# A change to a kernel

A Trainium2 kernel in raw Bass. Each change is traced through the code before it is run; then its result is given, and at the end why.

## The inputs

From the reference program:

~~~python
D_MODEL = 1024
BATCH = 1
SEQ = 512
DEPTH = 1
CONV_DIM = D_MODEL
CONV_KERNEL = 31
SSM_EXPAND = 2
SSM_DIM = SSM_EXPAND * D_MODEL
SSM_HEAD_DIM = 64
SSM_HEADS = SSM_DIM // SSM_HEAD_DIM
SSM_GROUPS = 4
SSM_STATE = 128
SSM_CONV = 4
SSM_CHUNK = 128
SSM_BC = 2 * SSM_GROUPS * SSM_STATE
FFN_DIM = 2816
FFN_CONV = 3
DN_ALPHA = (2 * DEPTH) ** 0.25
DN_BETA = (8 * DEPTH) ** -0.25
LN_EPS = 1e-5
RMS_EPS = 1e-5
IN_SIZES = (2 * CONV_DIM, SSM_DIM, SSM_DIM + SSM_BC, SSM_HEADS, D_MODEL, D_MODEL)
IN_DIM = sum(IN_SIZES)
DEPTH_2 = 2
N_META = 16
MIX_WIDTH = D_MODEL
ATTN_WIDTH = MIX_WIDTH // 2
CONV_WIDTH = MIX_WIDTH - ATTN_WIDTH
HEAD_DIM = 64
N_Q_HEADS = ATTN_WIDTH // HEAD_DIM
N_KV_HEADS = 2
GROUP = N_Q_HEADS // N_KV_HEADS
KV_WIDTH = N_KV_HEADS * HEAD_DIM
CONV_GROUPS = 8
CONV_K = 3
WINDOW = 128
BLOCK = 128
LEAD_PAD = BLOCK - N_META
ROPE_THETA = 500000.0
ROT_DIM = HEAD_DIM // 4
D_FF = 4 * D_MODEL
IN_WIDTH = ATTN_WIDTH + 2 * KV_WIDTH + 3 * CONV_WIDTH
def setup_inputs(seed=0):
    out = dict(first_inputs(seed))
    for name, value in second_inputs(seed + 1).items():
        if name != "x":
            out[name + "_2"] = value
    return out
def setup_inputs(seed=0):
    import zlib
    import numpy as np
    out = dict(_drawn_inputs(seed))
    spreads = {}
    factors = {'conv_dw_b': 4.177,
     'conv_ln_g': 3.74,
     'conv_ln_b': 7.72,
     'ssm_conv_b': 6.191,
     'ssm_d': 6.994,
     'ssm_norm_w': 3.715,
     'ffn_dw_b': 6.411,
     'sinks_2': 8.0}
    for name, (base, spread) in spreads.items():
        noise = np.random.default_rng([zlib.crc32(name.encode()), seed]).standard_normal(out[name].shape)
        drawn = base * np.exp(spread * noise) if base else spread * noise
        out[name] = __import__('jax').numpy.asarray(drawn.astype(out[name].dtype))
    for name, factor in factors.items():
        out[name] = (out[name] * factor).astype(out[name].dtype)
    return out
~~~

## The kernel

This version passes the check below. Parts that the changes do not touch are left out, as marked.

~~~python
import math
from contextlib import ExitStack
import numpy as np
import concourse.bass as bass
from concourse import mybir
F32 = mybir.dt.float32
F32R = mybir.dt.float32r
ALU = mybir.AluOpType
ACT = mybir.ActivationFunctionType
AX_X = mybir.AxisListType.X
P = 128
D = 1024
KD = D // P
T = 512
SSM = 2 * D
HEADS, HEAD_P = SSM // 64, 64
GROUPS, STATE, CHUNK = 4, 128, 128
CHUNKS = T // CHUNK
# ... lines 19 to 32 left out
X_PARTS = 4
DT_AT = 6
META = 16
L = T + META
# ... lines 37 to 45 left out
ROT, THETA = 16, 500000.0
NEG = -1.0e30
UNIT = 16 * P
# ... lines 49 to 70 left out
WORK, _ = make_plan(True)
# ... lines 72 to 79 left out
SOURCE = _source()
# ... lines 81 to 93 left out
NCOLS = _place_cols()
# ... lines 95 to 98 left out
def build(nc, xT, metaT, wstream, cols_d, heads_d, const1_d, const2_d, acs_d, outT):
    ctx = ExitStack()
    with ctx:
        sems = {}
        def sem(name):
            sems[name] = ctx.enter_context(nc.semaphore(name))
            return sems[name]
# ... lines 106 to 110 left out
        const1 = fixed("const1", N1)
        cols = fixed("cols", NCOLS + 8)
        scrap = iter(8 * [cols[:, NCOLS + j:NCOLS + j + 1] for j in range(8)])
        raw = [fixed(f"raw{s}", UNIT) for s in range(2)]
        whi = [fixed(f"whi{s}", UNIT, F32R) for s in range(2)]
        wlo = [fixed(f"wlo{s}", UNIT, F32R) for s in range(2)]
        ahi = fixed("ahi", KD * L, F32R)
        alo = fixed("alo", KD * L, F32R)
        mu, std, rstd = (nc.alloc_sbuf_tensor_at(name, [P, L], F32, offset=top[0] + 4 * L * j)
# ... lines 120 to 125 left out
        TB = 4 * T
        H0 = (R_END - R - 4 * KD * L) // 256 * 256
        x_in = at("x_in", 32 * TB, KD * T)
# ... lines 129 to 142 left out
        dtt = [at(f"dtt{s}", ssd0 + s * TB, T, parts=32) for s in range(8)]
        heads = at("heads", ssd0 + 31 * TB, 8, parts=32)
        yn_lo = at("yn_lo", 0, XT * T, F32R)
        yn_hi = at("yn_hi", 16 * TB, XT * T, F32R)
        VW = T + TAPS - 1
# ... lines 148 to 151 left out
        t0 = ssd0 + 16 * TB
        sumsq = [std, rstd, at("sumsq2", t0, T), at("sumsq3", t0 + TB, T)]
        rst = at("rst", t0, T)
        ring = [at(f"ring{s}", t0 + s * TB, T) for s in range(2)]
        ysq = [at(f"ysq{s}", t0 + (4 + s) * TB, T) for s in range(2)]
        ysq4 = [at(f"ysq4{s}", ssd0 + b * TB, T) for s, b in enumerate((4, 5, 6, 11))]
# ... lines 158 to 163 stand in the diff
        gb = at("gb", ssd0 + 8 * TB, KD * T)
        ga = at("ga", 8 * TB, KD * T)
        chi = at("chi", 16 * TB, KD * T, F32R)
        clo = at("clo", 0, KD * T, F32R)
        mixhi = at("mixhi", 24 * TB, KD * T, F32R)
        mixlo = at("mixlo", v0, KD * T, F32R)
# ... lines 170 to 211 left out
        PS = ctx.enter_context(nc.psum_tensor("PS", [P, 8 * 512], F32))
        def bank(b, n=512, off=0, parts=P):
            return PS[0:parts, b * 512 + off:b * 512 + off + n]
        def wide(b):
            return PS[:, b * 512:(b + 2) * 512].rearrange("p (a c) -> p a c", a=2)[:, :, 0:HALF]
        class Span:
# ... lines 218 to 222 left out
            def half(self, t, k, h, stride=L):
                c = k * stride + self.first * (stride == L) + h * self.n // 2
                return t[:, c:c + self.n // 2]
            def cols(self, t, h):
                return t[:, h * self.n // 2:(h + 1) * self.n // 2]
            def fit(self, ap):
                return split2(ap) if self.parts == 2 else ap
            def psum(self, b):
                return wide(b) if self.parts == 2 else bank(b)
            def tile(self, slot, m):
                return self.psum((slot * 2 + m) * self.parts)
        every = Span(True)
        def split_banks(stage, span, u):
            if span.parts == 2:
# ... lines 237 to 247 left out
            return (1,) if b == 0 else (0, 1)
        def split2(ap):
            return ap.rearrange("p (a c) -> p a c", a=2)
        def col(name, k):
            a = COLS[name][0]
# ... lines 253 to 263 stand in the diff
        unit_done, tile0_done = sem("unit_done"), sem("tile0_done")
        psum_free = [sem(f"psum_free{s}") for s in range(2)]
        out_done = sem("out_done")
        turn = {"pool": sem("turn_pool")}
        class Counter:
            def __init__(self, s, base=0):
                self.sem, self.base = s, base
        def norm_sems(name, what="pe act dve hi lo"):
            return {a: sem(f"{name}_{a}") for a in what.split()}
        def after(eng, counter, value):
            eng.wait_ge(counter.sem, value + counter.base)
        n_in, n_conv, n_1, n_2 = ({a: Counter(s) for a, s in norm_sems(name).items()}
# ... lines 276 to 288 left out
        xin_ok, vout_ok = sem("xin_ok"), sem("vout_ok")
# ... lines 290 to 319 left out
        def square_read(n, k):
            return (n is n_2) * (KD - 2) + max(k, 1)
        def centred(k, pe_odd):
            return k + 1 + (0 if pe_odd else max(k - 1, 0))
        def summed(pe_odd):
            return KD + (0 if pe_odd else KD)
# ... lines 326 to 335 left out
                eng.sem_inc(turn[who])
        def units(stage, body, first=0, end=None):
            for u in range(first, stage.n if end is None else end):
                body(u // 2, u % 2)
        @block.sync
        def _(sp):
# ... lines 342 to 352 stand in the diff
            with sp.Fori((WORK["gate_b"].u0 + 1) // 2, UNITS // 2) as i:
                for s in range(2):
                    sp.wait_ge(lo_ready, 2 * i + s - 1)
                    sp.dma_start(raw[s][:, :], wstream[bass.ds(2 * i + s, 1)].rearrange("a p n -> (a p) n")
                                 ).then_inc(raw_in[s], 16)
            for u in range(UNITS // 2 * 2, UNITS):
                sp.wait_ge(lo_ready, u - 1)
                sp.dma_start(raw[u % 2][:, :], wstream[u]).then_inc(raw_in[u % 2], 16)
            last = span_of(LAYERS - 1)
            for h in range(2):
                for k in range(KD):
                    after(sp, layers[-1]["n_mpost"]["dve"], h * KD + k + 1)
                    sp.dma_start(outT[:, k, h * T // 2:(h + 1) * T // 2], last.half(hres, k, h)).then_inc(out_done, 16)
            sp.wait_ge(out_done, 32 * KD)
        @block.gpsimd
        def _(pool):
            def low(u):
                pool.wait_ge(hi_ready, u + 1)
# ... lines 371 to 376 stand in the diff
                    hold(pool, zs_ok, 2 * g + (j // 2 + 1), "pool")
                    t = cut(xbc, g * (GP * T) + j * T, T)
                    nc.gpsimd.tensor_tensor(t, t, zs[j][:, :], ALU.mult).then_inc(yg_ok, 1)
                for j in range(GP):
                    gated(j)
            def add_squares(n, span):
                a = acc2[:, 0:span.n]
                for k in range(1, KD):
                    after(pool, n["sq"], k + 1)
                    nc.gpsimd.drain()
                    nc.gpsimd.tensor_tensor(a, sq3[0][:, 0:span.n] if k == 1 else a, sq3[k % 2][:, 0:span.n], ALU.add
# ... lines 388 to 392 left out
        def _(pe):
            def passes(out, w, blk, hi, lo, first, last):
                wh, wl = (t[:, blk * P:(blk + 1) * P] for t in w)
                n = len(out)
                for o, h in zip(out, hi):
                    nc.tensor.matmul(o, wh, h, start=first, stop=False)
                for o, h in zip(out, lo):
# ... lines 400 to 403 left out
            def claim(stage, i, s):
                hold(pe, lo_ready, stage.u0 + s + 1 + 2 * i, "pe")
                hold(pe, psum_free[stage.slot(s)], stage.used(i, s), "pe")
            def tile(stage, hi, lo, width, parts, s, m, ks, base=None, stride=None, first=0):
                slot = stage.slot(s)
                base = slot * 2 * parts if base is None else base
                out = [bank(base + m * parts + h, width) for h in range(parts)]
                for k in ks:
                    cs = [k * (stride or width * parts) + first + h * width for h in range(parts)]
                    mm = passes(out, w2[slot], m * stage.nk + k, [hi[:, c:c + width] for c in cs],
                                [lo[:, c:c + width] for c in cs], k == 0, k == stage.nk - 1)
                if ks[-1] == stage.nk - 1:
                    mm.then_inc(tile0_done if m < stage.nm - 1 else unit_done, 1)
# ... lines 417 to 467 left out
            def spin(turns, b=7):
                for _ in range(turns):
                    nc.tensor.matmul(bank(b, 128, 384), ident, ones, start=True, stop=True)
            def first_mean(n, ready, b):
                pe.wait_ge(ready, FIRST)
                nc.tensor.matmul(bank(b), ones, acc1[:, :], start=True, stop=True).then_inc(n["pe"].sem, 1)
            def shifted_sums(n, ready, src, sums):
# ... lines 475 to 477 left out
                chunk_sums(src[:, (KD - 1) * T:KD * T], False, True, 7).then_inc(n["pe"].sem, 1)
# ... lines 479 to 481 left out
                chunk_sums(sq1[(KD - 1) % 2], False, True, 6).then_inc(n["pe"].sem, 1)
# ... lines 483 to 488 left out
            def shifted_rows(n, ready, src, sums):
                spin(3, 5)
                shifted_sums(n, ready, src, sums)
                spread_row(n, REST, mu, 4)
                spin(4, 5)
                spread_row(n, RECIP, rstd, 5)
            def mean(n, ready):
                pe.wait_ge(ready, KD)
                nc.tensor.matmul(bank(4), ones, acc1[:, :], start=True, stop=True).then_inc(n["pe"].sem, 1)
            def chunk_sums(squares, first, last, b=6):
                for c in range(CHUNKS):
                    mm = nc.tensor.matmul(PS[32 * c:32 * c + 32, b * 512:b * 512 + P], ones[:, 0:32],
                                          squares[:, c * P:(c + 1) * P], start=first, stop=last)
                return mm
            def variance(n, pe_odd=True):
                if pe_odd:
                    spin(5)
                    for k in range(KD):
                        after(pe, n["act"], k + 1)
                        chunk_sums(sq1[k % 2], k == 0, k == KD - 1).then_inc(n["pe"].sem, 1)
                else:
                    after(pe, n["dve"], summed(False))
                    chunk_sums(acc1, True, True).then_inc(n["pe"].sem, 1)
            def spread(n, pe_odd=True):
                after(pe, n["dve"], summed(pe_odd) + 1)
                for c in range(CHUNKS):
                    row = ident[:, 32 * c:32 * c + 1].to_broadcast([P, P])
                    mm = nc.tensor.matmul(bank(5, P, c * P), row, rstd[:, 0:P], start=True, stop=True)
                mm.then_inc(n["pe"].sem, 1)
            def normed(n):
                return lambda k: after(pe, n["lo"], k + 1)
            def sum_squares(n, nk, b, span=every):
                after(pe, n["acc"], nk)
                w = span.width
                for h in range(span.parts):
                    mm = nc.tensor.matmul(bank(b + h, w), ones, acc2[:, h * w:(h + 1) * w], start=True, stop=True)
                mm.then_inc(n["pe"].sem, 1)
            def linear2(stage, hi, lo, span, *args, **more):
                linear(stage, hi, lo, span.width, span.parts, *args, **more)
            def sum_half(n, h, count, b, span):
                after(pe, n["acc"], count)
                nc.tensor.matmul(bank(b, span.n // 2), ones, span.cols(acc2, h), start=True, stop=True
                                 ).then_inc(n["pe"].sem, 1)
            def first_units(stage, w, n, span, amid):
                for h in range(2):
                    orders = [(k, (0, 1)) for k in range(KD)] if h == 0 and w[1] is not w2[stage.slot(1)] else [
                        (k, (u,)) for u in range(2) for k in range(KD)]
                    for step, (k, us) in enumerate(orders):
                        after(pe, n["lo"], h * KD + k + 1)
                        for u in us:
                            if h == 0 and k == 0:
                                pe.wait_ge(lo_ready, stage.u0 + u + 1)
                            for m in range(2):
                                half_tile(stage, w[u], u, m, h, [k], ahi, alo, span, L,
                                          (unit_done if m else tile0_done) if h and k == KD - 1 else None)
                        if h == 0 and step == amid[0]:
                            amid[1]()
            def unscaled_rest(n, stage, span, end=None):
                slot = stage.slot(1)
                def sums():
                    pe.wait_ge(psum_free[slot], stage.used(0, 1) + 1)
                    sum_squares(n, KD, (slot * 2 + 1) * span.parts, span)
                amid = {2: sums}
                if end is None:
                    amid[3] = lambda: after(pe, n["std"], 1)
                linear2(stage, ahi, alo, span, None, 0, None, amid, end, stride=L, first=span.first, begun=2)
            def unscaled(n, stage, span=every, end=None):
                slot = stage.slot(0)
                def sums():
                    pe.wait_ge(psum_free[slot], stage.used(0, 0) + 1)
                    sum_squares(n, KD, (slot * 2 + 1) * span.parts, span)
                linear2(stage, ahi, alo, span, normed(n), 4, {1: sums}, {2: lambda: after(pe, n["std"], 1)}, end,
                        stride=L, first=span.first)
# ... lines 562 to 580 stand in the diff
                for j, t in enumerate((dtt[6], dtt[5])):
                    for c in range(CHUNKS):
                        mm = nc.tensor.transpose(bank(4, 32, j * 128 + c * 32), t[0:32, c * P:(c + 1) * P],
                                                 const1[0:32, 0:32])
                mm.then_inc(dt_ps, 1)
            def chunk_ends():
                pe.wait_ge(dt_tok, 1)
                nc.tensor.matmul(bank(5, 128), last_row, tok[:, 0:128], start=True, stop=True).then_inc(end_ps, 1)
            linear(WORK["xbc"], ahi, alo, T, hooks={DT_AT - 1: dt_tokens, DT_AT + 1: chunk_ends})
            pe.wait_ge(ends_ok, 1)
            def gate_unit(m):
                if m == 0:
                    claim(WORK["gate_b"], 0, 0)
                tile(WORK["gate_b"], ahi, alo, T, 1, 0, m, range(KD), 4 + 2 * WORK["gate_b"].slot(0))
            stage = WORK["z_glu"]
            for g in range(GROUPS):
                def z_glu(u, m):
                    if m == 0:
                        claim(stage, 2 * g + u // 2, u % 2)
                    tile(stage, ahi, alo, T, 1, u % 2, m, range(KD), 4 + 2 * stage.slot(u % 2))
                def x_transposes(j):
                    hold(pe, x_ok, g * GP + (j + 1), "pe")
                    hold(pe, xdt_ok, g * GP + max(j - 1, 0), "pe")
                    for c in range(CHUNKS):
# ... lines 605 to 683 left out
            def group_scales():
                pe.wait_ge(ss_rec, 1)
                for g in range(GROUPS):
                    r = slice(32 * g, 32 * g + 1)
                    nc.tensor.matmul(bank(4 + g), ones[r, :], rst[r, :], start=True, stop=True).then_inc(ss_bc, 1)
# ... lines 689 to 707 left out
            for i in range(KD // 2):
                for t in range(2):
                    hold(pe, psum_free[0], (stage.u0 + 1) // 2 + 2 * i + (t - 1), "pe")
                    for s in range(2):
# ... lines 712 to 721 left out
                        mm.then_inc(unit_done, 1)
            shifted_rows(n_2, r2_ok, res2, sums_2)
            spin(11, 6)
            for l, y in enumerate(layers):
# ... lines 726 to 736 left out
                def part(u, m, ks=range(KD)):
                    if m == 0 and ks[0] == 0:
                        i, s = (u - 1) // 2, (u - 1) % 2
                        pe.wait_ge(lo_ready, stage.u0 + u + 1)
# ... lines 741 to 752 left out
                pe.wait_ge(const2_in, 16 * (l + 1))
# ... lines 754 to 843 left out
                for h in range(2):
                    for u in (2, 3):
# ... lines 846 to 848 left out
                        for m in range(2):
                            half_tile(stage, w2[slot], u, m, h, range(KD), ahi, alo, span, L,
                                      (unit_done if m else tile0_done) if h else layer_sems["half_done"])
# ... lines 852 to 857 left out
                for h in range(2):
                    if h:
                        linear2(WORK[f"up{h}_{l}"], ahi, alo, span, stride=L, first=span.first)
# ... lines 861 to 864 left out
                sums_at = stage.slot(0) * 4 + 2 if span.parts == 2 else 1
                for h in range(2):
                    for u in (KD - 2, KD - 1):
                        slot = stage.slot(u % 2)
                        if h == 0:
                            claim(stage, u // 2, u % 2)
                        for ks in (range(FFH // 2), range(FFH // 2, FFH)):
                            half_tile(stage, w2[slot], u, 0, h, ks, f2hi, f2lo, span, span.n,
                                      (unit_done if h else layer_sems["half_done"]) if ks[0] else None)
                            if h and u == KD - 2 and ks[0] == 0:
                                sum_half(y["n_mpost"], 0, KD, sums_at, span)
                if l + 1 == LAYERS:
                    sum_half(y["n_mpost"], 1, KD + 2, sums_at + 2, span)
        @block.scalar
        def _(act):
# ... lines 880 to 888 stand in the diff
                    return
                slot = stage.slot(s)
                hold(act, unit_done, stage.u0 + s + 1 + 2 * i, "act")
                hold(act, raw_in[slot], 16 * i + 16 * ((stage.u0 + s) // 2 + 2), "act")
                nc.scalar.activation(whi[slot][:, :], raw[slot][:, :], ACT.Copy).then_inc(hi_ready, 1)
            def evacuate(stage, body, first=0, end=None):
# ... lines 895 to 897 left out
                units(stage, unit, first, end)
            def ln_squares(n, src, beside=None, pe_odd=True):
                for k in range(KD):
                    if beside and k in beside:
                        beside[k]()
                    after(act, n["dve"], centred(k, pe_odd))
                    if pe_odd and k > 1:
                        after(act, n["pe"], k)
                    nc.scalar.activation(sq1[k % 2][:, :], src[:, k * T:(k + 1) * T], ACT.Square).then_inc(n["act"].sem, 1)
            def ln_std(n, pe_odd=True):
                after(act, n["pe"], 1 + KD if pe_odd else 2)
                nc.scalar.activation(std[:, 0:P], bank(6, P), ACT.Sqrt, bias=col("eps5", 0), scale=1.0 / D
                                     ).then_inc(n["act"].sem, 1)
            def carried(n, dst, tiles=range(FIRST, KD)):
                for k in tiles:
                    c = slice(k * T, (k + 1) * T)
                    nc.scalar.activation(dst[:, c], alo[:, c].bitcast(F32), ACT.Copy, scale=ALPHA).then_inc(n["hi"].sem, 1)
            def shifted_square(n, src, k):
# ... lines 916 to 918 left out
                nc.scalar.activation(sq1[k % 2][:, :], src[:, k * T:(k + 1) * T], ACT.Square).then_inc(n["act"].sem, 1)
# ... lines 920 to 923 left out
            def shifted_copies(n):
                after(act, n["pe"], 5)
                nc.scalar.activation(rstd[:, 0:T], bank(5), ACT.Copy).then_inc(n["act"].sem, 1)
                after(act, n["dve"], OFF)
                nc.scalar.activation(mu[:, 0:T], bank(4), ACT.Copy).then_inc(n["act"].sem, 1)
            def ln_out(n, src, g, b, func, dst, hi, tiles=range(KD), pe_odd=True, count=None):
                for k in tiles:
                    after(act, n["dve"], (summed(pe_odd) + 1 if count is None else count) + k + 1)
                    nc.scalar.activation(dst(k), src[:, k * T:(k + 1) * T], func, bias=col(b, k), scale=col(g, k))
                    if hi is not None:
                        drain()
                        nc.scalar.activation(hi[:, k * T:(k + 1) * T], dst(k), ACT.Copy).then_inc(n["hi"].sem, 1)
# ... lines 936 to 938 left out
            def split_spare(j, u):
                act.wait_ge(raw_in[u % 2], 16 * (u // 2 + 1))
                nc.scalar.activation(wx[j][0][:, :], raw[u % 2][:, :], ACT.Copy).then_inc(hi_ready, 1)
            def split_unit(u, done):
                act.wait_ge(unit_done, done)
                act.wait_ge(raw_in[u % 2], 16 * (u // 2 + 1))
                nc.scalar.activation(whi[u % 2][:, :], raw[u % 2][:, :], ACT.Copy).then_inc(hi_ready, 1)
            def square_half(n, q, h, src, span):
                after(act, n["acc"], q - 1)
                nc.scalar.activation(span.cols(sq3[q % 2], h), src, ACT.Square).then_inc(n["sq"].sem, 1)
            def root_half(n, nk, h, b, span):
                after(act, n["pe"], h + 1)
                nc.scalar.activation(span.cols(std, h), bank(b, span.n // 2), ACT.Sqrt, bias=col("eps6", 0),
                                     scale=1.0 / (nk * P)).then_inc(n["std"].sem, 1)
            def fold_half(post, n, g, k, h, span):
                after(act, post["dve"], h * KD + k + 1)
                nc.scalar.activation(span.half(ahi, k, h), span.half(hres, k, h), ACT.Copy, scale=col(g, k)
                                     ).then_inc(n["hi"].sem, 1)
            def square(n, k, src, span=every):
# ... lines 958 to 960 left out
                nc.scalar.activation(dst if src.shape == dst.shape else split2(dst), src, ACT.Square).then_inc(n["sq"].sem, 1)
            def root(n, nk, b, span=every):
                after(act, n["pe"], 1)
                nc.scalar.activation(span.fit(std[:, 0:span.n]), span.psum(b), ACT.Sqrt, bias=col("eps6", 0),
                                     scale=1.0 / (nk * P)).then_inc(n["std"].sem, 1)
            def fold(n, g, k, span=every):
# ... lines 967 to 976 stand in the diff
            nc.scalar.activation(dtt[0][:, :], bank(0, parts=32), ACT.Identity, bias=heads[:, 0:1]
                                 ).then_inc(psum_free[0], 1)
            stage = WORK["glu0"]
            split_next(stage, 0, 0)
            nc.scalar.activation(sig[0][:, 0:T], bank(2 * stage.slot(0) + 1), ACT.Sigmoid).then_inc(sig_ok, 1)
            def dt_exponential():
                drain()
                nc.scalar.activation(dtt[1][:, :], dtt[0][:, :], ACT.Abs)
                nc.scalar.activation(heads[:, 2:3], heads[:, 1:2], ACT.Exp)
# ... lines 986 to 1007 left out
            nc.scalar.activation(tok[:, :], bank(4, 256), ACT.Copy).then_inc(dt_tok, 1)
# ... lines 1009 to 1017 left out
            def x_copy(g, j):
                nc.scalar.activation(x_slot[j % 2][:, :], cut(xbc, g * (GP * T) + j * T, T), ACT.Copy).then_inc(x_ok, 1)
            def group_start(g):
                nc.scalar.activation(b_slot[:, :], cut(xbc, g * T + BT0 * T, T), ACT.Copy).then_inc(b_ok, 1)
# ... lines 1022 to 1032 left out
            for g in range(GROUPS):
# ... lines 1034 to 1073 left out
                def bt_copy():
                    hold(act, bt_ps, g + 1, "act")
                    hold(act, st_ps, g, "act")
                    nc.scalar.activation(bt_sb[:, 0:384], bank(2, 384), ACT.Copy).then_inc(bt_ok, 1)
# ... lines 1078 to 1106 left out
            for s in range(2):
                act.wait_ge(acs_in[s], 16 * (HEADS // 2 + 1))
# ... lines 1109 to 1136 left out
            def ssm_out_unit(i, s, slot):
                hold(act, ring_used, 2 * i, "act")
                nc.scalar.activation(ring[s][:, :], bank(2 * slot), ACT.Copy).then_inc(psum_free[slot], 1)
# ... lines 1140 to 1154 left out
            def mix_unit(i, s, slot):
                for m in range(2):
                    hold(act, mix_ok, 4 * i + (2 * s + m + 1), "act")
                    c = 2048 * i + (2 * s + m) * T
                    nc.scalar.activation(cut(mixhi, c, T), cut(gb, c, T), ACT.Copy).then_inc(mixhi_ok, 1)
# ... lines 1160 to 1172 left out
            def up_unit(i, s, slot):
# ... lines 1174 to 1181 left out
                nc.scalar.activation(cut(fhi, 2 * T * i + s * T, T), fg[s][1][:, :], ACT.Copy).then_inc(fhi_ok, 1)
# ... lines 1183 to 1185 left out
            act.dma_start(hres[:, :].rearrange("p (k t) -> p k t", k=KD)[:, :, 0:META], metaT).then_inc(meta_in, 16)
# ... lines 1187 to 1197 left out
            act.wait_ge(meta_in, 16)
# ... lines 1199 to 1201 left out
            for l, y in enumerate(layers):
                after(act, y["pad_ok"], 1)
                act.dma_start(const2[:, :], const2_d).then_inc(const2_in, 16)
# ... lines 1205 to 1207 left out
                for u in range(3):
# ... lines 1209 to 1212 left out
                    act.wait_ge(unit_done, stage.u0 + u + 1)
# ... lines 1214 to 1287 left out
                for k in range(4):
                    nc.scalar.activation(span.of(ahi, k), span.of(ya, k), ACT.Copy
                                         ).then_inc(y["n_attn"]["hi"].sem, 1)
                for k in range(4):
                    after(act, y["n_conv"]["dve"], k + 1)
                    nc.scalar.activation(ahi[:, (4 + k) * L:(5 + k) * L], nv[k % 2][:, :], ACT.Copy
                                         ).then_inc(y["n_conv"]["hi"].sem, 1)
# ... lines 1295 to 1301 left out
                def out_half(u, h, m):
# ... lines 1303 to 1306 left out
                    else:
                        act.wait_ge(unit_done, stage.u0 + u + 1)
                    src = bank(split_banks(stage, span, u) + 2 * m + h, span.n // 2)
# ... lines 1310 to 1339 left out
                W = span.n
                for h in range(2):
# ... lines 1342 to 1354 left out
                    def first_relus(s):
                        act.wait_ge(unit_done, stage.u0 + s + 1)
                        for m in range(2):
                            rows = rl[2 * s + m][:, 0:W]
# ... lines 1359 to 1401 left out
                sums_1 = sums_at + (1 if span.parts == 2 else 2)
# ... lines 1403 to 1414 left out
                root_half(y["n_mpost"], KD, 1, sums_1, span)
# ... lines 1416 to 1420 left out
        def _(dve):
            drain = nc.vector.drain
            v = nc.vector
            def low(s, n, after_pool=None):
                hold(dve, hi_ready, n + 1, "dve")
                if after_pool is not None:
                    dve.wait_ge(lo_ready, after_pool)
                v.tensor_tensor(wlo[s][:, :], raw[s][:, :], whi[s][:, :].bitcast(F32), ALU.subtract
                                ).then_inc(lo_ready, 1)
            def low_at(u, after_pool=False):
                low(u % 2, u, u if after_pool else None)
            def low_next(stage, i, s):
# ... lines 1433 to 1439 stand in the diff
                        t = src[:, k * T:(k + 1) * T]
                        v.scalar_tensor_tensor(t, bank(4), -1.0 / D, t, ALU.mult, ALU.add).then_inc(n["dve"].sem, 1)
                    if k == 1 and not pe_odd:
                        after(dve, n["act"], 1)
                        v.tensor_copy(acc1[:, :], sq1[0][:, :]).then_inc(n["dve"].sem, 1)
                    elif k > 1 and not pe_odd:
                        after(dve, n["act"], k)
                        drain()
                        v.tensor_tensor(acc1[:, :], acc1[:, :], sq1[(k - 1) % 2][:, :], ALU.add).then_inc(n["dve"].sem, 1)
                for u in units:
# ... lines 1450 to 1460 stand in the diff
                    after(dve, n["hi"], k + 1)
                    c = slice(k * T, (k + 1) * T)
# ... lines 1463 to 1469 stand in the diff
                        act_low(k - 2)
                if hi is not None:
                    act_low(KD - 2)
                    act_low(KD - 1)
            def shift(n, src, k, b):
                t = src[:, k * T:(k + 1) * T]
                return v.scalar_tensor_tensor(t, bank(b), -1.0 / (FIRST * P), t, ALU.mult, ALU.add)
            def carry(n, src, ks):
                for k in ks:
                    after(dve, n["hi"], k - FIRST + 1)
                    t, c = src[:, k * T:(k + 1) * T], slice(k * T, (k + 1) * T)
                    v.scalar_tensor_tensor(t, ahi[:, c].bitcast(F32), ALPHA, t, ALU.mult, ALU.add)
            def shifts(n, src, b):
                after(dve, n["pe"], 1)
                drain()
                for k in (FIRST, FIRST + 1, *range(FIRST), *range(FIRST + 2, KD)):
                    o = shift(n, src, k, b)
# ... lines 1487 to 1489 left out
            def square_sum(n, k, sums):
                after(dve, n["act"], k + 1)
                drain()
                v.tensor_tensor(sums[:, :], sq1[0][:, :] if k == 1 else sums[:, :], sq1[k % 2][:, :], ALU.add
                                ).then_inc(square_sums, 1)
            def shifted_sum(src, k, done):
                a = src[:, FIRST * T:(FIRST + 1) * T] if k == FIRST + 1 else acc1[:, :]
                drain()
                v.tensor_tensor(acc1[:, :], a, src[:, k * T:(k + 1) * T], ALU.add).then_inc(done, 1)
            def shifted_norm(n, src, lo, each, rows, copied):
                t = src[:, (KD - 1) * T:KD * T]
                drain()
                v.tensor_tensor(sq1[(KD - 1) % 2][:, :], t, t, ALU.mult).then_inc(n["dve"].sem, 1)
# ... lines 1503 to 1511 left out
                v.reciprocal(rstd[:, 0:P], std[:, 0:P]).then_inc(n["dve"].sem, 1)
# ... lines 1513 to 1522 left out
                def act_low(k):
                    after(dve, n["hi"], FIRST + k + 1)
                    c = slice(k * T, (k + 1) * T)
                    v.tensor_tensor(lo[:, c], src[:, c], ahi[:, c].bitcast(F32), ALU.subtract).then_inc(n["lo"].sem, 1)
                for k in range(KD):
                    t = src[:, k * T:(k + 1) * T]
                    drain()
                    v.tensor_tensor(t, t, rows[0], ALU.mult).then_inc(n["dve"].sem, 1)
# ... lines 1531 to 1540 left out
            def add_up(tile, done):
                drain()
                v.tensor_tensor(acc1[:, :], acc1[:, :], tile, ALU.add).then_inc(done, 1)
            def lows(n, k, src, first, span=every):
                after(dve, n["hi"], k + 1)
                v.tensor_tensor(span.of(alo, first + k), src, span.of(ahi, first + k).bitcast(F32), ALU.subtract
                                ).then_inc(n["lo"].sem, 1)
            def add_square(n, k, span=every):
# ... lines 1549 to 1553 left out
                else:
                    v.tensor_tensor(a, a, q, ALU.add).then_inc(n["acc"].sem, 1)
            def low_spare(j, u):
                dve.wait_ge(hi_ready, u + 1)
                v.tensor_tensor(wx[j][1][:, :], raw[u % 2][:, :], wx[j][0][:, :].bitcast(F32), ALU.subtract
                                ).then_inc(lo_ready, 1)
            def add_square_half(n, q, h, span):
# ... lines 1561 to 1563 left out
                v.tensor_tensor(a, a, span.cols(sq3[q % 2], h), ALU.add).then_inc(n["acc"].sem, 1)
            def residual_half(n, g, span, h, hn, hg, beside):
# ... lines 1566 to 1568 left out
                def low_half(k):
                    if hn is not None:
                        after(dve, hn["hi"], h * KD + k + 1)
                        v.scalar_tensor_tensor(span.half(alo, k, h), span.half(hres, k, h), col(hg, k),
                                               span.half(ahi, k, h).bitcast(F32), ALU.mult, ALU.subtract
                                               ).then_inc(hn["lo"].sem, 1)
                for k in range(KD):
# ... lines 1576 to 1578 left out
                    v.tensor_tensor(r, r, t, ALU.add).then_inc(n["dve"].sem, 1)
# ... lines 1580 to 1584 left out
            def fold(n, g, k, span):
                after(dve, n["hi"], k + 1)
                v.scalar_tensor_tensor(span.of(alo, k), span.of(hres, k), col(g, k), span.of(ahi, k).bitcast(F32),
                                       ALU.mult, ALU.subtract).then_inc(n["lo"].sem, 1)
            def row_scale(n, span=every):
                after(dve, n["std"], 1)
                v.reciprocal(rstd[:, 0:span.n], std[:, 0:span.n])
                drain()
            def residual(n, g, span, each):
                row_scale(n, span)
                for k in range(KD):
                    t, h = span.of(zres, k), span.of(hres, k)
                    v.scalar_tensor_tensor(t, t, col(g, k), rstd[:, 0:span.n], ALU.mult, ALU.mult)
                    drain()
                    v.tensor_tensor(h, h, t, ALU.add).then_inc(n["dve"].sem, 1)
                    each(k)
            def folding(n, g, span=every):
                def each(k):
                    if k:
                        fold(n, g, k - 1, span)
                    if k == KD - 1:
                        fold(n, g, k, span)
# ... lines 1607 to 1618 stand in the diff
                    for u in tiles:
                        src, acc = cut(vpad, u * VW + w, T), cut(vout, u * T, T)
                        wc = col("conv_w", u * TAPS + w)
                        if isinstance(w, int) and w == 0:
                            v.tensor_scalar(acc, src, wc, col("conv_b", u), ALU.mult, ALU.add)
                        else:
                            v.scalar_tensor_tensor(acc, src, wc, acc, ALU.mult, ALU.add)
            stage = WORK["glu0"]
# ... lines 1627 to 1665 left out
            def dt_sums():
# ... lines 1667 to 1670 left out
                v.scalar_tensor_tensor(dt_[:, :], q_[:, :], 2.0, x_[:, :], ALU.mult, ALU.add).then_inc(dt_ready, 1)
# ... lines 1672 to 1694 left out
            for g in range(0, GROUPS):
                def y_out(j):
# ... lines 1697 to 1703 left out
                    v.tensor_tensor(t, t, e, ALU.add).then_inc(y_ok, 1)
# ... lines 1705 to 1728 left out
                v.tensor_tensor(cbm[:, :].rearrange("p (c t) -> p c t", c=CHUNKS),
                                bank(3).rearrange("p (c t) -> p c t", c=CHUNKS),
                                causal.unsqueeze(1).to_broadcast([P, CHUNKS, P]), ALU.mult).then_inc(cbm_ok, 1)
# ... lines 1732 to 1790 left out
            for s in range(2):
                dve.wait_ge(acs_in[s], 16 * (HEADS // 2 + 1))
# ... lines 1793 to 1799 left out
            def y_low(k):
# ... lines 1801 to 1804 left out
                v.tensor_tensor(yn_lo[:, c], xbc[:, c], yn_hi[:, c].bitcast(F32), ALU.subtract).then_inc(ylo_ok, 1)
# ... lines 1806 to 1840 left out
            def mix_unit(i, s):
                slot = stage_c.slot(s)
                g = stage_c.u0 + s + 1
                for m in range(2):
# ... lines 1845 to 1853 left out
                    v.tensor_tensor(cut(gb, c, T), cut(gb, c, T), cut(ga, c, T), ALU.add).then_inc(mix_ok, 1)
# ... lines 1855 to 1862 left out
            def w_o_tile(k):
# ... lines 1864 to 1866 left out
                else:
                    dve.wait_ge(unit_done, stage_w.u0 + u + 1)
# ... lines 1869 to 1929 left out
            def down_tile(k):
# ... lines 1931 to 1936 left out
                dve.wait_ge(unit_done, 2 * k + stage_d.u0 + 2)
# ... lines 1938 to 1940 left out
                else:
                    v.tensor_tensor(res2[:, c], res2[:, c], bank(4 + 2 * t), ALU.add).then_inc(n_2["dve"].sem, 1)
# ... lines 1943 to 1959 left out
            for l, y in enumerate(layers):
# ... lines 1961 to 1978 left out
                dve.wait_ge(const2_in, 16 * (l + 1))
# ... lines 1980 to 1982 left out
                def rope(j):
# ... lines 1984 to 1990 left out
                    v.tensor_tensor(dst, rot[:, 0:L], rot[:, L:2 * L], ALU.add).then_inc(y["rope_ok"].sem, 1)
# ... lines 1992 to 1995 left out
                def gated(j):
                    dve.wait_ge(unit_done, stage.u0 + 4 + j)
# ... lines 1998 to 2009 left out
                def b_gate(j):
# ... lines 2011 to 2013 left out
                    else:
                        dve.wait_ge(unit_done, stage.u0 + u + 1)
# ... lines 2016 to 2022 left out
                v.tensor_tensor(vt, vt, rstd[:, :], ALU.mult).then_inc(y["vch_ok"].sem, 1)
# ... lines 2024 to 2054 left out
                def output(n):
# ... lines 2056 to 2064 left out
                    v.tensor_tensor(o3, bank(far + 2, 256).rearrange("p (j n) -> p j n", j=4),
                                    den.unsqueeze(2).to_broadcast([P, 4, 64]), ALU.mult).then_inc(y["o_ok"].sem, 1)
# ... lines 2067 to 2143 left out
                W = span.n
                for h in range(2):
                    stage = WORK[f"up{h}_{l}"]
                    rl_ok, f_ok, f2hi_ok, f2lo_ok = (y[f"{a}{h}"] for a in ("rl_ok", "f_ok", "f2hi_ok", "f2lo_ok"))
                    def up_body(i, s):
# ... lines 2149 to 2156 left out
                        for m in range(2):
                            c = 4 * W * i + (2 * s + m) * W
                            hold(dve, f2hi_ok, 4 * i + (2 * s + m + 1), "dve")
                            v.tensor_tensor(cut(f2lo, c, W), rl[2 * s + m][:, 0:W], cut(f2hi, c, W).bitcast(F32),
                                            ALU.subtract).then_inc(f2lo_ok.sem, 1)
# ... lines 2162 to 2168 left out
                for u in range(KD - 2):
                    slot = stage.slot(u % 2)
                    dve.wait_ge(unit_done, stage.u0 + u + 1)
                    t = span.fit(span.of(zres, u))
                    v.tensor_tensor(t, t, span.tile(slot, 0), ALU.add).then_inc(psum_free[slot], 1)
# ... lines 2174 to 2178 left out
                def zadd(u, h):
                    if h:
                        dve.wait_ge(unit_done, stage.u0 + u + 1)
# ... lines 2182 to 2226 left out
    def pairs(stage, b, order=None):
# ... lines 2228 to 2287 left out
def _constants():
# ... lines 2289 to 2296 left out
    half = ROT // 2
# ... lines 2298 to 2337 left out
~~~

## The check

Each version is built for the chip and then run in the instruction-level simulator with its race detector on. The run must end, and the outputs must be finite and agree with the reference within bounds. A version can fail by a data race, a semaphore race, a deadlock, NaN or inf, wrong values, a read of memory that it has not written, or a refusal by the build. The simulator fills memory that was never written with NaN and refuses most reads of bytes that still belong to an earlier tile. The race detector takes semaphore waits and drains, with what follows from them, as order. Queue order serves between TensorE's matmuls and transposes, except in the row-tile case below; on another engine it does not order a compute instruction's write after an earlier compute instruction's read, whatever the distance. It also counts as data races, when nothing orders them, two engines on one PSUM bank and 32-partition quadrant, reads included; two matmuls from different row tiles of one tiling mode into one bank and quadrant; and two Pool instructions in which different Q7 cores both read or both write the same 16 partitions, the cores being counted from each operand's start partition. A wait on an engine's compute instruction covers its earlier compute instructions. Most reads of SBUF or PSUM bytes last written under another tensor's name are refused, padding included.

## Change 1, to the kernel above

~~~diff
--- before.py
+++ after.py
@@ -158,6 +158,7 @@
         sq1 = ysq
         acc1 = at("acc1", t0 + 6 * TB, T)
         sums_1, sums_2 = at("sums_1", t0, T), at("sums_2", t0 + 7 * TB, T)
+        x_sum = [*ysq, acc1, sums_1]
         sig = [mu, std]
         cbm = at("cbm", vo0 + 8 * TB, T)
         m_slot += [at(f"m_slot{s}", vo0 + (2 * s - 2) * TB, T) for s in (2, 3)]
@@ -253,11 +254,16 @@
             if isinstance(k, int):
                 return cols[:, a + k:a + k + 1]
             return cols[:, bass.ds(k + a, 1)]
+        def dt_block(t):
+            return t[:, 0:KD * P].rearrange("p (k n) -> p k n", k=KD)[:, :, 0:HEADS]
+        def chunked(t):
+            return t.rearrange("p (c n) -> p c n", c=CHUNKS)
         def cut(t, start, n):
             return t[:, start:start + n] if isinstance(start, int) else t[:, bass.ds(start, n)]
         ident, ones = const1[:, 0:128], const1[:, 128:256]
         causal, last_row = const1[:, 256:384], const1[:, 384:512]
-        params_in, meta_in, const2_in = sem("params_in"), sem("meta_in"), sem("const2_in")
+        const_in, params_in, meta_in, const2_in = sem("const_in"), sem("params_in"), sem("meta_in"), sem("const2_in")
+        glu_hi, glu_lo = sem("glu0_half_hi"), sem("glu0_half_lo")
         x_in_s = [sem(f"x_loaded{j}") for j in range(X_PARTS)]
         raw_in = [sem(f"raw_in{s}") for s in range(2)]
         hi_ready, lo_ready = sem("whi_ready"), sem("wlo_ready")
@@ -342,11 +348,8 @@
             for j in range(X_PARTS):
                 c = slice(j * KD // X_PARTS * T, (j + 1) * KD // X_PARTS * T)
                 sp.dma_start(x_in[:, c], xT[:, c]).then_inc(x_in_s[j], 16)
-            sp.dma_start(const1[:, :], const1_d).then_inc(params_in, 16)
-            sp.dma_start(cols[:, 0:NCOLS], cols_d).then_inc(params_in, 16)
-            sp.dma_start(heads[:, 0:2], heads_d).then_inc(params_in, 16)
-            for s in range(2):
-                sp.dma_start(raw[s][:, :], wstream[SOURCE[s]]).then_inc(raw_in[s], 16)
+            sp.dma_start(raw[1][:, :], wstream[SOURCE[1]]).then_inc(raw_in[1], 16)
+            sp.dma_start(raw[0][:, 0:KD * P], wstream[SOURCE[0]][:, 0:KD * P]).then_inc(raw_in[0], 16)
             for u in range(2, WORK["gate_b"].u0 + 1):
                 sp.wait_ge(lo_ready, u - 1)
                 sp.dma_start(raw[u % 2][:, :], wstream[SOURCE[u]]).then_inc(raw_in[u % 2], 16)
@@ -371,6 +374,19 @@
                 pool.wait_ge(lo_ready, u)
                 nc.gpsimd.tensor_tensor(wlo[u % 2][:, :], raw[u % 2][:, :], whi[u % 2][:, :].bitcast(F32),
                                         ALU.subtract).then_inc(lo_ready, 1)
+            half = slice(0, KD * P)
+            pool.wait_ge(raw_in[1], 16)
+            nc.gpsimd.tensor_copy(whi[1][:, half], raw[1][:, half]).then_inc(glu_hi, 1)
+            nc.gpsimd.drain()
+            nc.gpsimd.tensor_tensor(wlo[1][:, half], raw[1][:, half], whi[1][:, half].bitcast(F32), ALU.subtract
+                                    ).then_inc(glu_lo, 1)
+            pool.wait_ge(hi_ready, 1)
+            nc.gpsimd.tensor_tensor(dt_block(wlo[0]), dt_block(raw[0]), dt_block(whi[0]).bitcast(F32), ALU.subtract
+                                    ).then_inc(lo_ready, 1)
+            half = slice(KD * P, UNIT)
+            pool.wait_ge(hi_ready, 2)
+            nc.gpsimd.tensor_tensor(wlo[1][:, half], raw[1][:, half], whi[1][:, half].bitcast(F32), ALU.subtract
+                                    ).then_inc(lo_ready, 1)
             with pool.Fori(0, GROUPS) as g:
                 def gated(j):
                     hold(pool, y_ok, g * GP + (j + 1), "pool")
@@ -562,19 +578,37 @@
             def free_banks(stage):
                 for k in range(2):
                     pe.wait_ge(psum_free[stage.slot(k)], stage.used(0, k))
-            pe.wait_ge(params_in, 48)
-            mean(n_in, xin_ok)
-            variance(n_in)
-            spin(8)
-            spread(n_in)
-            spin(16)
-            pair = WORK["dt"], WORK["glu0"]
-            for stage in pair:
-                claim(stage, 0, 0)
+            pe.wait_ge(const_in, 16)
+            for j in range(X_PARTS):
+                pe.wait_ge(xin_ok, j + 1)
+                mm = nc.tensor.matmul(bank(4), ones, x_sum[j][:, :], start=j == 0, stop=j == X_PARTS - 1)
+            mm.then_inc(n_in["pe"].sem, 1)
+            for k in range(KD):
+                after(pe, n_in["act"], k + 1)
+                chunk_sums(sq1[k % 2], k == 0, k == KD - 1).then_inc(n_in["pe"].sem, 1)
+                if k < KD - 2:
+                    spin(1)
+            spin(4, 5)
+            after(pe, n_in["dve"], KD + 1)
+            for c in range(CHUNKS):
+                r = slice(32 * c, 32 * c + 1)
+                mm = nc.tensor.matmul(bank(4 + c, P), ones[r, :], rstd[r, 0:P], start=True, stop=True)
+            mm.then_inc(n_in["pe"].sem, 1)
+            spin(7, 3)
+            def dt_tile(k):
+                a, b, w = ahi[:, k * T:(k + 1) * T], alo[:, k * T:(k + 1) * T], slice(k * P, k * P + HEADS)
+                nc.tensor.matmul(bank(0, parts=HEADS), whi[0][:, w], a, start=k == 0, stop=False)
+                nc.tensor.matmul(bank(0, parts=HEADS), whi[0][:, w], b, start=False, stop=False)
+                return nc.tensor.matmul(bank(0, parts=HEADS), wlo[0][:, w], a, start=False, stop=k == KD - 1)
+            pe.wait_ge(glu_lo, 1)
+            pe.wait_ge(lo_ready, 1)
             for k in range(KD):
                 after(pe, n_in["lo"], k + 1)
-                for stage in pair:
-                    tile(stage, ahi, alo, T, 1, 0, 0, [k])
+                mm = dt_tile(k)
+                if k == KD - 1:
+                    mm.then_inc(unit_done, 1)
+                tile(WORK["glu0"], ahi, alo, T, 1, 0, 0, [k])
+            pe.wait_ge(lo_ready, 2)
             tile(WORK["glu0"], ahi, alo, T, 1, 0, 1, range(KD))
             def dt_tokens():
                 pe.wait_ge(dt_ready, 2)
@@ -880,9 +914,6 @@
             drain = nc.scalar.drain
             def table(func):
                 nc.scalar.activation(next(scrap), ident[:, 0:1], func)
-            def split_first(u):
-                act.wait_ge(raw_in[u % 2], 16 * (u // 2 + 1))
-                nc.scalar.activation(whi[u % 2][:, :], raw[u % 2][:, :], ACT.Copy).then_inc(hi_ready, 1)
             def split_next(stage, i, s):
                 if isinstance(i, int) and stage.u0 + 2 * i + s + 2 >= UNITS:
                     hold(act, unit_done, stage.u0 + s + 2 * i + 1, "act")
@@ -967,10 +998,18 @@
                 t = span.of(hres, k)
                 nc.scalar.activation(span.of(ahi, k), t, ACT.Copy, scale=col(g, k)).then_inc(n["hi"].sem, 1)
                 square(n, k, t, span)
-            act.wait_ge(params_in, 48)
+            act.dma_start(const1[:, :], const1_d).then_inc(const_in, 16)
+            act.wait_ge(const_in, 16)
+            act.dma_start(cols[:, 0:NCOLS], cols_d).then_inc(params_in, 16)
+            act.dma_start(heads[:, 0:2], heads_d).then_inc(params_in, 16)
             table(ACT.Sqrt)
-            ln_squares(n_in, x_in, {2: lambda: split_first(0), 4: lambda: split_first(1)})
+            ln_squares(n_in, x_in)
+            act.wait_ge(params_in, 32)
             ln_std(n_in)
+            act.wait_ge(raw_in[0], 16)
+            nc.scalar.activation(dt_block(whi[0]), dt_block(raw[0]), ACT.Copy).then_inc(hi_ready, 1)
+            act.wait_ge(raw_in[1], 16)
+            nc.scalar.activation(whi[1][:, KD * P:UNIT], raw[1][:, KD * P:UNIT], ACT.Copy).then_inc(hi_ready, 1)
             ln_out(n_in, x_in, "ln_in_g", "ln_in_b", ACT.Identity, lambda k: x_in[:, k * T:(k + 1) * T], ahi)
             stage = WORK["dt"]
             split_next(stage, 0, 0)
@@ -1433,7 +1472,7 @@
                 low(stage.slot(s), 2 * i + (stage.u0 + s + 2))
             def tap(acc, ps, w, sh, n=T):
                 return v.scalar_tensor_tensor(acc[:, sh:n], ps[:, 0:n - sh], w, acc[:, sh:n], ALU.mult, ALU.add)
-            def layer_norm(n, src, hi, lo, each=None, pe_odd=True, units=(), late=None, rows=None):
+            def layer_norm(n, src, hi, lo, each=None, pe_odd=True, units=(), late=None):
                 after(dve, n["pe"], 1)
                 for k in range(KD + 1):
                     if k < KD:
@@ -1450,11 +1489,8 @@
                     low_at(u)
                 after(dve, n["act"], KD + 1)
                 v.reciprocal(rstd[:, 0:P], std[:, 0:P]).then_inc(n["dve"].sem, 1)
-                if rows is None:
-                    after(dve, n["pe"], KD + 2 if pe_odd else 3)
-                    rows = bank(5)
-                else:
-                    after(dve, n["act"], KD + 2)
+                after(dve, n["pe"], KD + 2 if pe_odd else 3)
+                rows = chunked(PS[:, 4 * 512:8 * 512])[:, :, 0:P] if pe_odd else chunked(bank(5))
                 def act_low(k):
                     if late and k == late[0]:
                         low_at(late[1])
@@ -1463,7 +1499,7 @@
                     v.tensor_tensor(lo[:, c], src[:, c], hi[:, c].bitcast(F32), ALU.subtract).then_inc(n["lo"].sem, 1)
                 for k in range(KD):
                     t = src[:, k * T:(k + 1) * T]
-                    v.tensor_tensor(t, t, rows, ALU.mult).then_inc(n["dve"].sem, 1)
+                    v.tensor_tensor(chunked(t), chunked(t), rows, ALU.mult).then_inc(n["dve"].sem, 1)
                     if each is not None:
                         each(k)
                     if hi is not None and k >= 2:
@@ -1607,12 +1643,12 @@
                 return each
             v3 = vpad[:, :].rearrange("p (k t) -> p k t", k=KD)
             v.memset(v3[:, :, 0:TAPS - 1], 0.0)
-            v.memset(acc1[:, :], 0.0)
-            for k in range(KD):
-                dve.wait_ge(x_in_s[k * X_PARTS // KD], 16)
-                add_up(x_in[:, k * T:(k + 1) * T], xin_ok)
-            layer_norm(n_in, x_in, ahi, alo, units=(0, 1))
-            low_at(2)
+            for j in range(X_PARTS):
+                dve.wait_ge(x_in_s[j], 16)
+                v.tensor_tensor(x_sum[j][:, :], x_in[:, 2 * j * T:(2 * j + 1) * T], x_in[:, (2 * j + 1) * T:(2 * j + 2) * T],
+                                ALU.add).then_inc(xin_ok, 1)
+            layer_norm(n_in, x_in, ahi, alo)
+            low_at(2, True)
             def long_taps(tiles, a, b, start=None):
                 for w in range(a, b) if start is None else [start + k for k in range(a, b)]:
                     drain()
~~~

### Trace

1. The hunks in order.
- `x_sum` names `ysq[0]`, `ysq[1]`, `acc1` and `sums_1`.
- `dt_block` is a view [128, 8, 32]. `chunked` is a view [128, 4, n/4].
- Semaphores `const_in`, `glu_hi` and `glu_lo` are added.
- SP drops the constant loads, loads `raw[1]` whole, and loads only columns 0:1024 of `raw[0]`.
- Pool gains one copy and three subtractions for units 0 and 1.
- PE gets a four-part mean in bank 4, K=1 row spreads into banks 4 to 7, a 32-column `dt_tile` in bank 0, and no `claim`.
- ACT drops `split_first`, issues the constant DMAs, and splits `dt_block(whi[0])` and the second half of `whi[1]`.
- DVE `layer_norm` loses `rows=` and reads four banks when `pe_odd`. The x sums become four adds, `units` goes, and `low_at(2, True)` replaces `low_at(2)`.

2. Input sums. For j=0, DVE waits `x_in_s[0]` at 16 and adds tiles 0 and 1. For j=3 it adds tiles 6 and 7. The SP slices are 2j·T to (2j+2)·T, so each wait covers its pair. PE waits `xin_ok` at 1 to 4, with start at j=0 and stop at j=3, and the four matmuls accumulate in bank 4. Each x tile enters once, and the scale stays -1/D. The removed memset and `add_up` served only the old running sum here.

3. Do the squares overwrite `x_sum[0]` and `x_sum[1]` too soon, since `sq1 = ysq`? ACT's Square k=0 waits for dve 1. That shift follows DVE's wait for pe 1, which is set by the last sum matmul and covers the earlier three. The overwrite is ordered. The same chain (DVE add, `xin_ok`, PE, pe 1, DVE) orders DVE's in-place shift of `x_in` after its earlier reads. `sums_1` sits at `t0`, four tiles below `ysq[0]`. The lines fixing `ssd0` and `v0` are left out, so its separation from `x_in` and `vpad` is not fully printed. `gb` at `ssd0 + 8*TB` and `t0` at `ssd0 + 16*TB` suggest a layout with `x_in` below `t0`, but do not prove it.

4. Squares. `sq1[k % 2]` at k=2 waits for pe 2, meaning mean plus chunk 0. At k=7 it waits for pe 7, meaning chunk 5. PE's chunk k waits for act k+1. After k=7 pe is 9, and `ln_std` waits for 1+KD = 9. DVE's reciprocal makes dve 9, and PE's spread waits for KD+1 = 9. The spread makes pe 10, and DVE waits for KD+2 = 10. The counts agree.

5. Are banks 4 to 7 free for the spread? Bank 4 was read by the eight DVE shifts, all before dve 9. Bank 6 was read by ACT before act 9, which the reciprocal waits for. Banks 5 and 7 held only `spin` output in columns 384:512, which nobody reads. The spread writes columns 0:128. Row tiles 0, 32, 64 and 96 each get their own bank, so no two row tiles of the 32-row mode meet in one bank. The spins are full-row matmuls on disjoint bytes. The single increment is on the last matmul; the Trainium skill's TensorE page states that matmuls finish in program order, including concurrent tiles.

6. Values. `chunk_sums` puts chunk c in all rows 32c to 32c+31, so `rstd[32c, 0:128]` is chunk c's row. `ones[r, :]` broadcasts it to 128 partitions. `chunked(PS[:, 2048:4096])[:, :, 0:P]` gives bank 4+c, columns 0:128, shape [128, 4, 128], which matches `chunked(t)`. The multiply has one PSUM input and stays within its four banks. Meanwhile PE uses bank 3 (spin), bank 0 (dt) and banks 2 and 3 (glu0). The last `after(pe, n_in["lo"], 8)` puts all DVE reads of banks 4 to 7 before later units.

7. Does another `pe_odd=True` caller still spread into bank 5? The callers for `n_conv` are left out. The False branch takes `chunked(bank(5))`, which `spread` still fills. Nothing printed shows a mismatch, nor a caller passing `rows=`.

8. Weights of unit 0. ACT writes 8 blocks of 32 columns of `whi[0]`, making hi_ready 1. Pool waits for it, writes the same view of `wlo[0]`, and makes lo_ready 1. `dt_tile` reads k·128 to k·128+32, k=0 to 7, exactly the written bytes. The unloaded half of `raw[0]` has no reader before unit 2 is loaded whole. That load waits for lo_ready 1, after both readers.

9. Unit 1. Pool copies columns 0:1024 of `raw[1]` to `whi[1]`, drains, subtracts and sets glu_lo 1. Drain closes the Pool read-after-write, and each core stays in its own partitions. ACT fills columns 1024:2048, making hi_ready 2, and Pool then subtracts, making lo_ready 2. PE's m=0 blocks 0 to 7 need glu_lo 1; m=1 blocks 8 to 15 need lo_ready 2, which is waited for. Reload of `raw[1]` (u=3) waits for lo_ready 2, and Pool's last increment covers its earlier reads.

10. Is Pool's `tensor_copy` into F32R legal and rounded like ACT's? Pool already writes F32R through `tensor_tensor`, and both operands are in SBUF. The Trainium skill does not say how a Pool copy rounds to this dtype. The low part is formed from whatever `whi[1]` holds. This stays a small residue.

11. Unit 2. `dt_tile` at k=7 raises unit_done to 1. ACT's `split_next(dt, 0, 0)` waits for unit_done 1 and raw_in[0] 32, then makes hi_ready 3. DVE waits for hi_ready 3 and lo_ready 2 before overwriting `wlo[0]` and making lo_ready 3. Pool's increments 1 and 2 precede DVE's, so no mixed increments can satisfy a wait. The glu0 tile m=0 raises tile0_done and m=1 raises unit_done to 2, as `tile` does. The dropped `claim` waits were lo_ready, replaced explicitly, and a first-use psum_free.

12. Constants. ACT waits for `const_in` 16 before `table`, and PE before `ones`. `params_in` receives two DMAs, 32, and ACT waits for 32 before `eps5`. The scrap columns lie at NCOLS and beyond, outside the cols DMA. `heads` is read by ACT after that wait. DVE's later column reads follow ACT's chain. No printed wait for 48 remains.

13. Cycle check. Pool's first copy needs only raw_in[1]. ACT's split needs only the statistics and loads. PE's dt needs ACT and Pool. Unit 2 needs dt. The chain runs forward with no loop.

14. Weighing. No certain fault was found. The riskiest access is the four-bank spread and read, closed by `after(pe, n_in["dve"], KD + 1)` and DVE's wait for `KD + 2`. The residue is the unseen placement of `sums_1`, the Pool F32R copy and the hidden `layer_norm` callers. The forecast is that the version passes.

Verdict before the run: it passes the check (chance of passing: 77 in 100).

### Result

The version passed the check. It also gave the right result on a Trainium2 chip.

## Why change 1 passed

A near version failed with a data race:

~~~text
PsumBankConflict: PSUM bank conflict (core 0): PE WRITE(PS) and the earlier DVE READ(PS) both use PSUM bank 7, partitions 0-31, and nothing orders them: the earlier instruction is DVE instruction #652 and engine PE is only synchronized with DVE instructions through #649.
Prior Instruction I-17286 : DVE TensorTensor out=[dt.float32@vout_93_set+1024:[[4096, 128], [1, 512]]] in=[dt.float32@vout_93_set+1024:[[4096, 128], [1, 512]], dt.float32@PS_set+2048:[[4096, 128], [512, 4], [1, 128]]] op=AluOpType.mult  update:S[ln_conv_dve]++1
[cut]
~~~

From that version to this one:

~~~diff
--- before.py
+++ after.py
@@ -529,6 +529,6 @@
                 after(pe, n["dve"], summed(pe_odd) + 1)
                 for c in range(CHUNKS):
-                    r = slice(32 * c, 32 * c + 1)
-                    mm = nc.tensor.matmul(bank(4 + c, P), ones[r, :], rstd[r, 0:P], start=True, stop=True)
+                    row = ident[:, 32 * c:32 * c + 1].to_broadcast([P, P])
+                    mm = nc.tensor.matmul(bank(5, P, c * P), row, rstd[:, 0:P], start=True, stop=True)
                 mm.then_inc(n["pe"].sem, 1)
             def normed(n):
@@ -590,5 +590,9 @@
                     spin(1)
             spin(4, 5)
-            spread(n_in)
+            after(pe, n_in["dve"], KD + 1)
+            for c in range(CHUNKS):
+                r = slice(32 * c, 32 * c + 1)
+                mm = nc.tensor.matmul(bank(4 + c, P), ones[r, :], rstd[r, 0:P], start=True, stop=True)
+            mm.then_inc(n_in["pe"].sem, 1)
             spin(7, 3)
             def dt_tile(k):
@@ -1487,5 +1491,5 @@
                 v.reciprocal(rstd[:, 0:P], std[:, 0:P]).then_inc(n["dve"].sem, 1)
                 after(dve, n["pe"], KD + 2 if pe_odd else 3)
-                rows = chunked(PS[:, 4 * 512:8 * 512])[:, :, 0:P]
+                rows = chunked(PS[:, 4 * 512:8 * 512])[:, :, 0:P] if pe_odd else chunked(bank(5))
                 def act_low(k):
                     if late and k == late[0]:
~~~

The easiest place to break is the new DVE read across banks 4 to 7, `rows = chunked(PS[:, 4 * 512:8 * 512])[:, :, 0:P]`. Each of the eight multiplies holds all four banks, so PE must write none of them until the last multiply is done. For `n_in` that holds. After the spread PE runs `spin(7, 3)` in bank 3 instead of the default bank 7, then `dt_tile` in bank 0 and the glu0 tile. Its last `after(pe, n_in["lo"], k + 1)` needs 8, and DVE raises that only after multiply 8.

The near version gave the same four-bank read to every `layer_norm`, and changed `spread` for all its callers. Its message names the `ln_conv_dve` multiply on `vout`, with PSUM input `[512, 4], [1, 128]`, against a PE write to bank 7. PE was synchronized with DVE only through #649, and the read was #652. The PE instruction is not named. The passing version keeps that norm on `chunked(bank(5))` and gives `spread` its bank 5 form back, so this DVE read no longer touches bank 7.

The deciding rule comes from the check and the message: two engines on one bank and quadrant need an order. The Trainium skill's PSUM page says such an overlap raises `PSUM_COLLISION` on the chip. The near version on a chip: not run.

The trace in hindsight. The forecast was right. Step 6 decided it, with step 5: PE stays in banks 0, 2 and 3 while DVE reads banks 4 to 7, and the wait for lo 8 closes the reads. Step 7 saw that the False branch still reads bank 5; the near version failed because its conv norm read banks 4 to 7 instead. The glu0 banks in step 6 and the callers in step 7 rested on left-out lines, as did the placement of `sums_1` in step 3. The pass settles those for the simulator, and the right result on the chip shows that the Pool copy into F32R of step 10 did no harm there.

To carry over. When a shared helper starts to read more PSUM banks, check for every caller what PE writes to each added bank before a wait covers the last read, filler matmuls such as `spin` included.
